# A change to a kernel

A Trainium2 kernel in Tile. Each change is traced through the code before it is run; then its result is given, and at the end why.

## The inputs

From the reference program:

~~~python
D_MODEL = 1024
BATCH = 1
SEQ = 2048
DEPTH = 1
CTX_LEN = 256
GRID_W = 64
ROPE_THETA = 10000.0
Q_BLOCK = 128
LN_EPS = 1e-5
RMS_EPS = 1e-6
SUBLN_EPS = 1e-5
MLA_HEADS = 8
MLA_NOPE = 64
MLA_ROPE = 32
MLA_V = 64
MLA_Q_LORA = 384
MLA_KV_LORA = 256
MLA_WIDTH = MLA_HEADS * MLA_V
MLA_SCALE = (MLA_NOPE + MLA_ROPE) ** -0.5
DIFF_HEADS = 4
DIFF_HD = 64
DIFF_WIDTH = DIFF_HEADS * 2 * DIFF_HD
DIFF_SCALE = DIFF_HD ** -0.5
IN_SPLITS = (
    MLA_Q_LORA,
    MLA_KV_LORA,
    MLA_ROPE,
    MLA_WIDTH,
    DIFF_WIDTH,
    DIFF_WIDTH,
    DIFF_WIDTH,
    DIFF_WIDTH,
    2 * D_MODEL,
)
N_IN = sum(IN_SPLITS)
IN_OFFSETS = tuple(int(o) for o in np.cumsum(IN_SPLITS)[:-1])
ALPHA = (2 * DEPTH) ** 0.25
BETA = (8 * DEPTH) ** -0.25
kernel_name = "hybrid_mla_diffattn_dit_layer"
_drawn_inputs = setup_inputs
def setup_inputs(seed: int = 0) -> dict:
    key = jax.random.key(seed)
    ks = jax.random.split(key, 20)
    nrm = lambda k, shape, s: jax.random.normal(k, shape, jnp.float32) * s
    L, D = DEPTH, D_MODEL
    return {
        "x": nrm(ks[0], (BATCH, SEQ, D), 1.0),
        "c": nrm(ks[1], (BATCH, D), 1.0),
        "ctx": nrm(ks[2], (BATCH, CTX_LEN, D), 1.0),
        "c_ctx": nrm(ks[3], (D,), 1.0),
        "w_mod": nrm(ks[4], (L, D, 3 * D), 0.5 * D ** -0.5),
        "b_mod": nrm(ks[5], (L, 3 * D), 0.01),
        "w_in": nrm(ks[6], (L, D, N_IN), D ** -0.5),
        "mla_q_norm": 1.0 + nrm(ks[7], (L, MLA_Q_LORA), 0.01),
        "mla_kv_norm": 1.0 + nrm(ks[8], (L, MLA_KV_LORA), 0.01),
        "w_uq": nrm(ks[9], (L, MLA_Q_LORA, MLA_HEADS * (MLA_NOPE + MLA_ROPE)), MLA_Q_LORA ** -0.5),
        "w_ukv": nrm(ks[10], (L, MLA_KV_LORA, MLA_HEADS * (MLA_NOPE + MLA_V)), MLA_KV_LORA ** -0.5),
        "diff_lambda": nrm(ks[11], (L, 4, DIFF_HD), 0.1),
        "diff_subln": 1.0 + nrm(ks[12], (L, 2 * DIFF_HD), 0.01),
        "w_oa": nrm(ks[13], (L, MLA_WIDTH, D), BETA * MLA_WIDTH ** -0.5),
        "w_ob": nrm(ks[14], (L, DIFF_WIDTH, D), BETA * DIFF_WIDTH ** -0.5),
        "w_out": nrm(ks[15], (L, D, D), BETA * D ** -0.5),
        "ln_g": 1.0 + nrm(ks[16], (L, D), 0.01),
        "ln_b": nrm(ks[17], (L, D), 0.01),
    }
def setup_inputs(seed=0):
    import zlib
    import numpy as np
    out = dict(_drawn_inputs(seed))
    spreads = {}
    factors = {'ctx': 8.0,
     'c_ctx': 8.0,
     'b_mod': 8.0,
     'mla_q_norm': 8.0,
     'mla_kv_norm': 8.0,
     'w_uq': 8.0,
     'w_ukv': 6.794,
     'diff_lambda': 8.0,
     'diff_subln': 64.0,
     'w_oa': 6.748,
     'ln_g': 31.871,
     'ln_b': 32.84,
     'w_ob': 3.148}
    for name, (base, spread) in spreads.items():
        noise = np.random.default_rng([zlib.crc32(name.encode()), seed]).standard_normal(out[name].shape)
        drawn = base * np.exp(spread * noise) if base else spread * noise
        out[name] = __import__('jax').numpy.asarray(drawn.astype(out[name].dtype))
    for name, factor in factors.items():
        out[name] = (out[name] * factor).astype(out[name].dtype)
    return out
~~~

## The kernel

This version passes the check below. Parts that the changes do not touch are left out, as marked.

~~~python
import math
from contextlib import ExitStack
import concourse.bass as bass
import concourse.tile as tile
from concourse import mybir
from concourse.masks import make_identity
from concourse._compat import with_exitstack
F32 = mybir.dt.float32
F32R = mybir.dt.float32r
F16 = mybir.dt.float16
I32 = mybir.dt.int32
AF = mybir.ActivationFunctionType
ALU = mybir.AluOpType
PSUM = bass.MemoryType.PSUM
DRAM = bass.MemoryType.DRAM
P = 128
D = 1024
NL = 2048
NC = 256
NT = NL + NC
KT = D // P
NKT = NT // P
H = 8
G = 4
LN_EPS = 1e-5
RMS_EPS = 1e-6
SUB_EPS = 1e-5
MLA_SCALE = 96.0 ** -0.5
DIFF_SCALE = 64.0 ** -0.5
LAM_INIT = 0.8 - 0.6 * math.exp(0.0)
ALPHA = 2.0 ** 0.25
PSC = 16384.0
LN_PSC = math.log(PSC)
VSC = 16384.0
WJ = 4
TBB = 1
STB = 3
BTB = 8
TPB = 4
FILL = (0.45, 0.6)
NG = 21
FK = 4
FO = 512
FB = 1
WZ0 = 1
WZT = 2
RB = 2
YR = 2
LOADC = 0.15
LEAD = 1
SPN = 3
ACC0 = 1.0
O_CQ, O_CKV, O_KR, O_GA, O_DQ, O_DK, O_DV, O_GD, O_MG = (
    0, 384, 640, 672, 1184, 1696, 2208, 2720, 3232)
MASK8 = [i ^ 8 for i in range(32)]
MASK16 = [i ^ 16 for i in range(32)]
@with_exitstack
def layer_kernel(ctx: ExitStack, tc: tile.TileContext, x, c, ctxt, c_ctx, w_mod, b_mod, w_in,
                 mla_q_norm, mla_kv_norm, w_uq, w_ukv, diff_lambda, diff_subln, w_oa, w_ob, w_out,
                 ln_g, ln_b, rope_m, rope_d, out):
    nc = tc.nc
    pe, dve, act, pool, sp = nc.tensor, nc.vector, nc.scalar, nc.gpsimd, nc.sync
    LQ = act
    x, ctxt = x[0], ctxt[0]
# ... lines 65 to 67 left out
    cp = ctx.enter_context(tc.tile_pool(name="consts", bufs=1))
    dr = ctx.enter_context(tc.tile_pool(name="scratch", bufs=1, space=DRAM))
    def dram(name, shape, dt):
        return dr.tile(shape, dt, tag=name, name=name)
# ... lines 72 to 76 left out
    kn_s = [dram(f"kn{t}", [P, 2, NT], F32) for t in range(4)]
    kr_s = dram("kr", [32, 2, NT], F32)
    dq_s = [dram(f"dq{g}", [64, 2, 2, NL], F32) for g in range(G)]
    dk_s = [dram(f"dk{g}", [2, 64, 2, NT], F32) for g in range(G)]
    oa_s = [[dram(f"oa{h}_{u}", [2, 64, 256], F32) for u in range(8)] for h in range(H)]
    od_s = dram("od", [P, G, NL], F32)
    gt_s = dram("gt", [P, 24, NL], F32)
    va_s = dram("va", [P, H // 2, NKT, P], F32)
    vd_s = dram("vd", [P, G, NKT, P], F32)
    y_s = [dram(f"y{b}", [P, KT, 256], F32) for b in range(8)]
    gr_s = dram("gr", [1, D], F32)
    ident = cp.tile([P, P], F32, tag="ident", name="ident")
    make_identity(nc, ident)
    ones = cp.tile([P, P], F32, tag="ones", name="ones")
    pool.memset(ones, 1.0)
    ones_r = cp.tile([P, P], F32R, tag="ones_r", name="ones_r")
    act.copy(ones_r, ones)
    def split(t32, hi, lo, eng_hi=act, eng_lo=dve):
        if eng_hi is act:
            act.copy(hi, t32)
        else:
            eng_hi.tensor_copy(hi, t32)
        eng_lo.tensor_tensor(lo, t32, hi.bitcast(F32) if hi.dtype == F32R else hi, op=ALU.subtract)
    def mm3(ps, w, m, first, last):
        (wh, wl), (mh, ml) = w, m
        pe.matmul(ps, wh, mh, start=first, stop=False)
        pe.matmul(ps, wh, ml, start=False, stop=False)
        pe.matmul(ps, wl, mh, start=False, stop=last)
    def rsqrt(tp, ms, n):
        r = tp.tile([P, 8], F32, tag="rs", name="rs_r", bufs=3)[:, :n]
        act.activation(r, ms, AF.Sqrt)
        dve.reciprocal(r, r)
        q = tp.tile([P, 8], F32, tag="rs", name="rs_q", bufs=3)[:, :n]
        dve.tensor_tensor(q, r, r, op=ALU.mult)
        dve.tensor_tensor(q, q, ms, op=ALU.mult)
        dve.tensor_scalar(q, q, -0.5, 1.5, op0=ALU.mult, op1=ALU.add)
        dve.tensor_tensor(q, q, r, op=ALU.mult)
        return q
    def row_rsqrt(tp, ps, s2, cnt, eps):
        parts = [tp.tile([P, 256], F32R, tag="t", name="s2p") for _ in range(2)]
        split(s2, parts[0], parts[1])
        for l in range(2):
            pe.matmul(ps, ones_r, parts[l], start=(l == 0), stop=(l == 1))
        ms, r, q = [tp.tile([P, 256], F32, tag="t", name=nm) for nm in ("ms", "rr", "rq")]
        dve.tensor_scalar(ms, ps, 1.0 / cnt, eps, op0=ALU.mult, op1=ALU.add)
        act.activation(r, ms, AF.Abs_reciprocal_sqrt)
        dve.tensor_tensor(q, r, r, op=ALU.mult)
        dve.scalar_tensor_tensor(q, q, -0.5, ms, op0=ALU.mult, op1=ALU.mult)
        dve.scalar_tensor_tensor(q, q, 1.5, r, op0=ALU.add, op1=ALU.mult)
        return q
    def rdma(o, i):
        return sp.dma_start(o.bitcast(F32) if o.dtype == F32R else o, i.bitcast(F32) if i.dtype == F32R else i)
    cols = cp.tile([P, 22], F32, tag="cols", name="cols")
    s1, shf = [[cp.tile([P, 2, 2], F32, tag=f"{nm}{jj}", name=f"{nm}{jj}") for jj in range(4)] for nm in ("s1", "shf")]
    sc = cp.tile([P, KT, 2], F32, tag="sc", name="sc")
    lamc = cp.tile([P, 4], F32, tag="lamc", name="lamc")
    subc = cp.tile([P, 1], F32, tag="subc", name="subc")
    vmax = cp.tile([P, 2, 36], F32, tag="vmax", name="vmax")
    pool.memset(vmax, 0.0)
    vsc = cp.tile([P, 4], F32, tag="vsc", name="vsc")
    zs = [cp.tile([P, 2, H + G], F32, tag=f"zs{u}", name=f"zs{u}") for u in range(8)]
    wi = w_in.rearrange("(j p) n -> p j n", p=P)
    with ExitStack() as st:
        ps_t = st.enter_context(tc.tile_pool(name="ppt", bufs=2, space=PSUM))
        ps_b = st.enter_context(tc.tile_pool(name="ppb", bufs=2, space=PSUM))
        ps_p = st.enter_context(tc.tile_pool(name="ppp", bufs=4, space=PSUM))
        hf_p = st.enter_context(tc.tile_pool(name="pxf", bufs=2, side="right"))
        xp = st.enter_context(tc.tile_pool(name="px", bufs=5, side="right"))
        rp = st.enter_context(tc.tile_pool(name="pwr", bufs=2, side="right"))
        wp = st.enter_context(tc.tile_pool(name="pww", bufs=2, side="right"))
        hp0 = st.enter_context(tc.tile_pool(name="ph0", bufs=1))
        mst = ExitStack()
        sp0 = mst.enter_context(tc.tile_pool(name="pm0", bufs=1))
        mp = mst.enter_context(tc.tile_pool(name="pm1", bufs=8))
        cc = sp0.tile([P, 2, KT], F32, tag="cc", name="cc")
        sp.dma_start(cc[:, 0, :], c[0].rearrange("(p j) -> p j", j=KT))
        sp.dma_start(cc[:, 1, :], c_ctx.rearrange("(p j) -> p j", j=KT))
        th = sp0.tile([P, 2, KT], F32, tag="th", name="th")
# ... lines 155 to 157 left out
        sc32 = sp0.tile([P, KT, 32], F32, tag="sc32", name="sc32")
        pool.memset(sc32, 0.0)
        dve.tensor_copy(sc32[:, :, 0:2], sc)
        rows = sp0.tile([22, P], F32, tag="rows", name="rows")
# ... lines 162 to 165 left out
        pr = ps_t.tile([P, 512], F32, tag="pt", name="pr")
# ... lines 167 to 169 left out
        lb = sp0.tile([P, 4, 64], F32, tag="lb", name="lb")
        act.dma_start(lb, diff_lambda[0].rearrange("a b -> (a b)").partition_broadcast(P))
        lpr = sp0.tile([P, 2, 64], F32, tag="lpr", name="lpr")
        dve.tensor_tensor(lpr, lb[:, 0:4:2, :], lb[:, 1:4:2, :], op=ALU.mult)
        lsum = sp0.tile([P, 2], F32, tag="lsum", name="lsum")
        dve.tensor_reduce(lsum, lpr, axis=mybir.AxisListType.X, op=ALU.add)
        lex = sp0.tile([P, 4], F32, tag="lex", name="lex")
# ... lines 177 to 181 left out
        dve.tensor_scalar(lamc[:, 2:3], lamc[:, 1:2].bitcast(I32), -math.log(2.0) * 2.0 ** -23,
                          math.log(2.0) * (127 + 15) - 0.15, op0=ALU.mult, op1=ALU.add)
        wm = w_mod.rearrange("(p j) n -> p j n", j=KT)
        sel = sp0.tile([P, 2], F32, tag="sel", name="sel")
        dve.tensor_reduce(sel, ident.rearrange("p (k r) -> p r k", r=32)[:, 0:2, :], axis=mybir.AxisListType.X, op=ALU.add)
        mrow = sp0.tile([P, 2048], F32, tag="mrow", name="mrow")
        def modulation(jj):
            pm = ps_b.tile([P, 512], F32, tag="pb", name="pm")
            for e in range(2):
                q = 4 * e + jj
                cs = slice(q * 256, (q + 1) * 256)
                wmt = mp.tile([P, KT, 256], F32, tag="wmt", name="wmt")
                sp.dma_start(wmt, wm[:, :, cs])
                pq = ps_p.tile([P, 512], F32, tag="pp", name="pq")
                for j in range(KT):
                    r0 = j % 4 * 32
                    pe.matmul(pq[r0:r0 + 32, :256], sc32[:, j, :], wmt[:, j, :], start=(j < 4), stop=(j >= 4))
                act.copy(mrow[:, cs], pq[:, :256])
                for a in range(2):
                    t = 2 * q + a
                    pe.matmul(pm[:, 2 * (2 * e + a):2 * (2 * e + a) + 2], mrow[:, t * P:(t + 1) * P], sel, start=True, stop=True)
            pmv = pm[:, :8].rearrange("p (t i) -> p t i", i=2)
            for e, dst in enumerate((shf[jj], s1[jj])):
                c0 = 8 * e + 2 * jj
                dve.tensor_tensor(dst, pmv[:, 2 * e:2 * e + 2, :], cols[:, c0:c0 + 2].unsqueeze(2).broadcast_to((P, 2, 2)), op=ALU.add)
            dve.tensor_scalar(s1[jj], s1[jj], 1.0, None, op0=ALU.add)
        hts = {}
        last_x = [None]
        def load_x(bi):
            src = x[(bi - 1) * 512:bi * 512, :] if bi > 0 else ctxt
            xt = []
            for r in range(4 if bi > 0 else 2):
                t = xp.tile([P, D], F32, tag="xt", name="xt")
                last_x[0] = sp.dma_start(t, src[r * P:(r + 1) * P, :]).ins
                xt.append(t)
            return xt
        def build_h(bi, xt, jj):
            lat = bi > 0
            i = 0 if lat else 1
            n = 512 if lat else 256
            slot = 0 if not lat else 1 + (bi - 1) % 2
            h = (hp if lat else hp0).tile([P, 2, 2, n], F32R, tag=f"hT{slot}_{jj}", name=f"hT{bi}_{jj}")
            for a in range(2):
                j = 2 * jj + a
                pt = ps_t.tile([P, 512], F32, tag="pt", name="pt")
                for r in range(n // P):
                    pe.transpose(pt[:, r * P:(r + 1) * P], xt[r][:, j * P:(j + 1) * P], ident)
                hf = hf_p.tile([P, 512], F32, tag="hf", name="hf")
                scale, shift = s1[jj][:, a, i:i + 1], shf[jj][:, a, i:i + 1]
                act.activation(h[:, 0, a, :], pt[:, :n], AF.Identity, bias=shift, scale=scale)
                dve.tensor_scalar(hf[:, :n], pt[:, :n], scale, shift, op0=ALU.mult, op1=ALU.add)
                (dve if a else pool).tensor_tensor(h[:, 1, a, :], hf[:, :n], h[:, 0, a, :].bitcast(F32), op=ALU.subtract)
            hts.setdefault(bi, []).append(h)
        def build_all(bi):
            xt = load_x(bi)
            for jj in range(4):
                build_h(bi, xt, jj)
        ready = {}
        def weights(c0, m):
            if c0 in ready:
                return ready.pop(c0)
            w, nj, mt = [], WJ * P // max(m, P), max(m, P)
            for j0 in range(0, KT, nj):
                raw = rp.tile([P, nj, mt], F32, tag="raw", name="raw", bufs=2 * KT // WJ)
                sp.dma_start(raw[:, :, :m], wi[:, j0:j0 + nj, c0:c0 + m])
                hl = [wp.tile([P, nj, mt], F32R, tag=f"w{i}", name=f"w{i}", bufs=2 * KT // WJ) for i in range(2)]
                split(raw[:, :, :m], hl[0][:, :, :m], hl[1][:, :, :m] if m >= P else hl[0][:, :, m:2 * m], eng_lo=pool)
                w += [[t[:, j, :] for t in hl] for j in range(nj)]
            return w
        xt0 = load_x(0)
# ... lines 252 to 258 left out
        bw = st.enter_context(tc.tile_pool(name="bw", bufs=1))
        bt = st.enter_context(tc.tile_pool(name="bt", bufs=BTB))
        sq = st.enter_context(tc.tile_pool(name="pst", bufs=STB))
        tp = st.enter_context(tc.tile_pool(name="pt_", bufs=TPB))
        hp = st.enter_context(tc.tile_pool(name="ph", bufs=1))
        csp = st.enter_context(tc.tile_pool(name="pcs", bufs=2))
        def project(w, bi, m, sub):
            n = 512 if bi > 0 else 256
            pp = ps_p.tile([P, 512], F32, tag="pp", name="pp")
            for j in range(KT):
                h = hts[bi][j // 2][:, :, j % 2, :]
                first, last = j == 0, j == KT - 1
                if m == P:
                    mm3(pp[:, :n], w[j], (h[:, 0], h[:, 1]), first, last)
                elif m < P:
                    for l in ((0, 1) if first else (1, 0)):
                        pe.matmul(pp[:(2 - l) * m, :n], w[j][0][:, :(2 - l) * m], h[:, l],
                                  start=(first and l == 0), stop=(last and l == 0))
            if m > P:
                for r in range(2):
                    ts = slice((2 * sub + r) * P, (2 * sub + r + 1) * P)
                    for j in range(KT):
                        h = hts[bi][j // 2][:, :, j % 2, ts]
                        mm3(pp[:, r * m:(r + 1) * m], (h[:, 0], h[:, 1]), w[j], j == 0, j == KT - 1)
                n = 256
            return pp, n, (256 + (bi - 1) * 512 if bi > 0 else 0) + sub * 256, (bi - 1) * 512
        def roped(tpool, pp, m, n, mask, tb):
            sh = tpool.tile([P, n], F32, tag="t", name="sh")
            qa = tpool.tile([P, n], F32, tag="t", name="qa")
            dve.stream_shuffle(sh[:m], pp[:m, :n], mask)
            dve.tensor_tensor(qa[:m], pp[:m, :n], tb[:m, 0, :], op=ALU.mult)
            pool.tensor_tensor(sh[:m], sh[:m], tb[:m, 1, :], op=ALU.mult)
            dve.tensor_tensor(qa[:m], qa[:m], sh[:m], op=ALU.add)
            return qa
        def paired(tiles, blocks):
            while tiles:
# ... lines 295 to 297 left out
                for bi in blocks:
                    if bi not in hts:
                        build_all(bi)
                    for (c0, m, done), w in zip(pair, ws):
                        if bi > 0 or not (c0 < O_CKV or O_DQ <= c0 < O_DK):
                            for sub in range(2 if m > P and bi > 0 else 1):
                                done(bi, *project(w, bi, m, sub))
                yield
        def tiles_c():
            def done(dst, k_side):
                def f(bi, pp, n, k0, i0):
                    o = csp.tile([P, 512], F32, tag="o", name="o")
                    act.copy(o[:, :n], pp[:, :n])
                    c0 = k0 if k_side else i0
                    sp.dma_start(dst[:, c0:c0 + n], o[:, :n])
                return f
            return ([(O_CKV + t * P, P, done(ckv_s[t], True)) for t in range(2)] +
                    [(O_CQ + t * P, P, done(cq_s[t], False)) for t in range(3)])
        def tiles_qk(blocks):
            b0 = max(blocks[0], 1)
            td = sq.tile([P, 2, 1024], F32, tag="td", name="td", bufs=1)
            sp.dma_start(td, rope_d[:, :, (b0 - 1) * 512:(b0 + 1) * 512])
            def done(t):
                m = P if t >= 0 else 32
                def f(bi, pp, n, k0, i0):
                    s = sq.tile([P, 2, 512], F32R, tag="st", name="st")
                    src = pp
                    if t < 0:
                        src = tp.tile([P, n], F32, tag="t", name="krl")
                        act.copy(src[:m], pp[m:2 * m, :n])
                        dve.tensor_tensor(src[:m], src[:m], pp[:m, :n], op=ALU.add)
                    if bi > 0:
                        if t >= 0:
                            tb = td[:, :, (bi - b0) * 512:(bi - b0 + 1) * 512]
                        else:
                            tb = sq.tile([32, 2, 512], F32, tag="st", name="tbk")
                            sp.dma_start(tb, rope_m[0:32, :, i0:i0 + 512])
                        src = roped(tp, src, m, 512, MASK16 if t >= 0 else MASK8, tb)
                    split(src[:m, :n], s[:m, 0, :n], s[:m, 1, :n])
                    if t < 0:
                        rdma(kr_s[:, :, k0:k0 + n], s[:m, :, :n])
                        return
                    for a in range(2):
                        sa = s[a * 64:(a + 1) * 64, :, :n]
                        if t < 4:
                            rdma(dk_s[t][:, :, a, k0:k0 + n].rearrange("l d n -> d l n"), sa)
                        else:
                            rdma(dq_s[t - 4][:, a, :, i0:i0 + n], sa)
                return f
            return ([(O_KR, 32, done(-1))] + [(O_DK + t * P, P, done(t)) for t in range(4)] +
                    [(O_DQ + t * P, P, done(4 + t)) for t in range(4)])
        def abs_max(kind, col, pp):
            dve.tensor_reduce(vmax[:, kind, col:col + 1], pp, axis=mybir.AxisListType.X, op=ALU.max,
                              apply_absolute_value=True)
        def tiles_v():
            def done(t):
                def f(bi, pp, n, k0, i0):
                    abs_max(1, t // 2 * 9 + k0 // 256, pp)
                    o = csp.tile([P, 512], F32, tag="o", name="ov")
                    act.copy(o, pp)
                    for r in range(2):
                        sp.dma_start(vd_s[:, t:t + 2, k0 // P + r, :], o[:, r * 256:(r + 1) * 256].rearrange("p (t d) -> p t d", d=P))
                return f
            return [(O_DV + t * P, 2 * P, done(t)) for t in (0, 2)]
        def tiles_gates():
            def done(t):
                def f(bi, pp, n, k0, i0):
                    o = csp.tile([P, 512], F32, tag="o", name="o")
                    act.activation(o, pp, AF.Tanh, scale=0.5)
                    if t < 8:
                        dve.scalar_tensor_tensor(o, o, 1.0, pp, op0=ALU.add, op1=ALU.mult)
                    sp.dma_start(gt_s[:, t, i0:i0 + 512], o)
                return f
            return [(O_GA + t * P if t < 4 else O_GD + (t - 4) * P, P, done(t)) for t in range(24)]
        wuq = [bw.tile([P, 3, 768], F32R, tag=f"wuq{i}", name=f"wuq{i}") for i in range(2)]
        wkv = [bw.tile([P, 2, 1024], F32R, tag=f"wkv{i}", name=f"wkv{i}") for i in range(2)]
        def up_weights():
            for k in range(2):
                raw = xp.tile([P, D], F32, tag="xt", name="rawk")
                src = w_ukv[k * P:(k + 1) * P, :].rearrange("p (h d) -> p h d", h=H)
                sp.dma_start(raw[:, :512].rearrange("p (h d) -> p h d", h=H), src[:, :, 0:64])
                sp.dma_start(raw[:, 512:].rearrange("p (h d) -> p h d", h=H), src[:, :, 64:128])
                split(raw, wkv[0][:, k, :], wkv[1][:, k, :], eng_lo=pool)
            for k in range(3):
                raw = xp.tile([P, D], F32, tag="xt", name="rawq")
                src = w_uq[k * P:(k + 1) * P, :].rearrange("p (h d) -> p h d", h=H)
                sp.dma_start(raw[:, :512].rearrange("p (h d) -> p h d", h=H), src[:, :, 0:64])
                sp.dma_start(raw[:, 512:768].rearrange("p (h d) -> p h d", h=H), src[:, :, 64:96])
                split(raw[:, :768], wuq[0][:, k, :], wuq[1][:, k, :], eng_lo=pool)
        def normed(ui):
            lat = ui > 0
            k0, i0 = ui * 256, (ui - 1) * 256
            cn = []
            for lo_k, hi_k, src, c0 in ((3, 5, ckv_s, k0), (0, 3, cq_s, i0)):
                if lo_k == 0 and not lat:
                    continue
                nk = hi_k - lo_k
                cf = [bt.tile([P, 256], F32, tag="t", name="cf") for _ in range(nk)]
                s2 = []
                for k in range(nk):
                    sp.dma_start(cf[k], src[k][:, c0:c0 + 256])
                    s2.append(bt.tile([P, 256], F32, tag="t", name="s2"))
                    act.activation(s2[k], cf[k], AF.Square)
                    if k > 0:
                        dve.tensor_tensor(s2[0], s2[0], s2[k], op=ALU.add)
                pr = ps_t.tile([P, 512], F32, tag="pt", name="prow")
                r = row_rsqrt(bt, pr[:, :256], s2[0], P * nk, RMS_EPS)
                ck = []
                for k in range(nk):
                    if k % 2 == 0:
                        cp2 = xp.tile([P, 2, 2, 256], F32R, tag="xt", name="cn")
                    ck.append(cp2[:, :, k % 2, :])
                    dve.scalar_tensor_tensor(cf[k], cf[k], cols[:, 16 + lo_k + k:17 + lo_k + k], r,
                                             op0=ALU.mult, op1=ALU.mult)
                    split(cf[k], ck[k][:, 0, :], ck[k][:, 1, :], eng_lo=pool)
                cn.append(ck)
            return cn
        def up(ui, cn):
            lat = ui > 0
            k0, i0 = ui * 256, (ui - 1) * 256
            def two(wt, nk, ck, c0):
                pb = ps_b.tile([P, 2, 256], F32, tag="pb", name="pb")
                for a in range(2):
                    for k in range(nk):
                        cs = slice(c0 + a * P, c0 + (a + 1) * P)
                        mm3(pb[:, a, :], (wt[0][:, k, cs], wt[1][:, k, cs]), (ck[k][:, 0, :], ck[k][:, 1, :]),
                            k == 0, k == nk - 1)
                return pb
            for tt in range(2):
                pb = two(wkv, 2, cn[0], tt * 256)
                s = sq.tile([P, 2, 2, 256], F32R, tag="st", name="kst")
# ... lines 429 to 431 left out
            for a in range(2):
                pb = ps_b.tile([P, 512], F32, tag="pb", name="pbv")
# ... lines 434 to 437 left out
                o = csp.tile([P, 512], F32, tag="o", name="vo")
                act.copy(o, pb)
                sp.dma_start(va_s[:, :, ui * 2 + a, :], o.rearrange("p (h d) -> p h d", d=P))
            if not lat:
                return
            tb = bt.tile([P, 2, 256], F32, tag="tb", name="tb", bufs=TBB)
            sp.dma_start(tb, rope_m[:, :, i0:i0 + 256])
            for tt in range(3):
                pb = two(wuq, 3, cn[1], tt * 256)
                s = sq.tile([P, 2, 2, 256], F32R, tag="st", name="qst")
                if tt < 2:
                    split(pb, s[:, 0], s[:, 1])
                    for a in range(2):
                        rdma(qn_s[2 * tt + a][:, :, i0:i0 + 256], s[:, :, a, :])
                    continue
                for a in range(2):
                    qa = roped(bt, pb[:, a, :], P, 256, MASK8, tb)
                    split(qa, s[:, 0, a], s[:, 1, a])
                    rdma(qr_s[a][:, :, i0:i0 + 256], s[:, :, a, :])
        def value_scale(kind):
            vm = bt.tile([P, 256], F32, tag="t", name="vm")
            dve.tensor_reduce(vm[:, 0:1], vmax[:, kind, :], axis=mybir.AxisListType.X, op=ALU.max)
            pvm = ps_t.tile([1, 512], F32, tag="pt", name="pvm")
            pe.transpose(pvm[:, :P], vm[:, 0:1], ident)
            vrow = bt.tile([1, 256], F32, tag="t", name="vrow")
            dve.tensor_reduce(vrow[:, 0:1], pvm[:, :P], axis=mybir.AxisListType.X, op=ALU.max)
            dve.tensor_scalar(vrow[:, 0:1], vrow[:, 0:1], 1e-30, 1.0 / VSC, op0=ALU.max, op1=ALU.mult)
            dve.tensor_copy(vrow[:, 1:2], vrow[:, 0:1])
            pvb = ps_t.tile([P, 512], F32, tag="pt", name="pvb")
            pe.matmul(pvb[:, 0:2], ones[0:1, :], vrow[:, 0:2], start=True, stop=True)
            act.copy(vsc[:, 2 + kind:3 + kind], pvb[:, 0:1])
            dve.reciprocal(vsc[:, kind:kind + 1], vsc[:, 2 + kind:3 + kind])
        def residual_gate():
            for hf in range(2):
                ga = tp.tile([P, 512], F32, tag="t", name="ga")
                for q in range(4):
                    wmt = xp.tile([P, KT, P], F32, tag="xt", name="wmg")
                    sp.dma_start(wmt, wm[:, :, 2048 + (4 * hf + q) * P:2048 + (4 * hf + q + 1) * P])
                    gq = ga[:, q * P:(q + 1) * P]
                    for j in range(KT):
                        if j == 0:
                            dve.tensor_scalar(gq, wmt[:, j, :], sc[:, j, 0:1], None, op0=ALU.mult)
                        else:
                            dve.scalar_tensor_tensor(gq, wmt[:, j, :], sc[:, j, 0:1], gq, op0=ALU.mult, op1=ALU.add)
                pg = ps_t.tile([1, 512], F32, tag="pt", name="pg")
                pe.matmul(pg, ones[:, 0:1], ga, start=True, stop=True)
                grow = bt.tile([1, 512], F32, tag="tb", name="grow", bufs=TBB)
                sp.dma_start(grow, b_mod[2048 + hf * 512:2560 + hf * 512].rearrange("(o n) -> o n", o=1))
                dve.tensor_tensor(grow, pg, grow, op=ALU.add)
                dve.tensor_scalar(grow, grow, 0.25, None, op0=ALU.mult)
                sp.dma_start(gr_s[:, hf * 512:(hf + 1) * 512], grow)
        def run(tiles, blocks, ups=()):
            ups = list(ups)
            cn = normed(ups[0]) if ups else None
            for _ in paired(tiles, blocks):
                if ups:
                    nx = normed(ups[1]) if len(ups) > 1 else None
                    up(ups.pop(0), cn)
                    cn = nx
        run(tiles_c(), (0, 1, 2))
        up_weights()
        run(tiles_qk((0, 1, 2)), (0, 1, 2), range(5))
        run(tiles_v(), (0, 1, 2))
        residual_gate()
        run(tiles_gates(), (1, 2))
        run(tiles_c(), (3, 4))
        for bi, jj in ((b, j) for b in (3, 4) for j in range(4)):
            with tc.issue_after(last_x[0]):
                rdma(hT_s[bi - 3][:, :, 2 * jj:2 * jj + 2, :], hts[bi][jj])
        qk = tiles_qk((3, 4))
        run(tiles_v(), (3, 4), range(5, 7))
        run(qk[:4], (3, 4), range(7, 9))
        value_scale(1)
        run(qk[4:] + tiles_gates()[NG:], (3, 4))
        value_scale(0)
    with ExitStack() as st:
        kp, qp_, vp = {}, {}, {}
        kp[1] = st.enter_context(tc.tile_pool(name="ck1", bufs=3))
        qp_[1] = st.enter_context(tc.tile_pool(name="cq1", bufs=1))
        vr = st.enter_context(tc.tile_pool(name="cvr", bufs=2))
        vp[1] = st.enter_context(tc.tile_pool(name="cv1", bufs=1))
        kp[0] = st.enter_context(tc.tile_pool(name="ck0", bufs=3))
        qp_[0] = st.enter_context(tc.tile_pool(name="cq0", bufs=2))
        spool = st.enter_context(tc.tile_pool(name="cs", bufs=5))
        sm = st.enter_context(tc.tile_pool(name="csm", bufs=12))
        vp[0] = st.enter_context(tc.tile_pool(name="cv0", bufs=1))
        op_ = st.enter_context(tc.tile_pool(name="co", bufs=1))
        ptp = st.enter_context(tc.tile_pool(name="cpt", bufs=4))
        p16 = st.enter_context(tc.tile_pool(name="c16", bufs=4))
        fh = st.enter_context(tc.tile_pool(name="fh", bufs=4, side="right"))
        fr = st.enter_context(tc.tile_pool(name="fr", bufs=FB, side="right"))
        fw = st.enter_context(tc.tile_pool(name="fw", bufs=FB, side="right"))
        fo = st.enter_context(tc.tile_pool(name="fo", bufs=1, side="right"))
        ps_s = st.enter_context(tc.tile_pool(name="cps", bufs=3, space=PSUM))
        ps_f = st.enter_context(tc.tile_pool(name="cpf", bufs=1, space=PSUM))
        ps_o = st.enter_context(tc.tile_pool(name="cpo", bufs=1, space=PSUM))
        lq = [sp]
        def ldma(o, i):
            lq[0].dma_start(o.bitcast(F32) if o.dtype == F32R else o, i.bitcast(F32) if i.dtype == F32R else i)
        def gate_weights(t, j0):
            c0 = O_GA + t * P if t < 4 else O_GD + (t - 4) * P
            w = [fw.tile([P, FK, P], F32R, tag=f"w{i}", name=f"fw{i}") for i in range(2)]
            raw = fr.tile([P, FK, P], F32, tag="raw", name="fraw")
            lq[0].dma_start(raw, wi[:, j0:j0 + FK, c0:c0 + P])
            split(raw, w[0], w[1], eng_lo=pool)
            return w
        def gate_units():
            ws = []
            for b in range(2, 4):
                hs = []
                for jj in range(4):
                    h = fh.tile([P, 2, 2, 512], F32R, tag="h", name="fhT")
# ... lines 550 to 558 left out
                for t in range(NG):
                    pp = ps_f.tile([P, 512], F32, tag="pf", name="pf")
# ... lines 561 to 569 left out
                    for c0 in range(0, 512, FO):
                        o = fo.tile([P, FO], F32, tag="fo", name="fo")
# ... lines 572 to 580 left out
        def after(ins):
            return tc.issue_after(ins) if ins is not None else ExitStack()
        def fill(n):
            acc[0] += n
            while acc[0] >= 1.0:
                with after(mark[0]), tc.high_priority(offset=-2000):
                    acc[0] -= next(filler, 1.0)
        def softmax_tile(qk, ks, scale, shift, zsum):
            s = spool.tile([P, NT], F32, tag="s", name="s")
            z = sm.tile([P, 4], F32, tag="z", name="z")
            for g in range(3):
                ps = ps_s.tile([P, 1024], F32, tag="ps", name="ps")
# ... lines 593 to 610 left out
        def new_pts():
            return [ptp.tile([P, 2, 9, 2, P], F16, tag="pt", name="pt") for _ in range(2)]
        def transposed(pts, i, s, shared):
            for e in range(2):
                hl = p16.tile([P, 2, 1152], F16, tag="hl", name="hl")
                se = s[:, e * 1152:(e + 1) * 1152]
                act.copy(hl[:, 0], se)
                (dve if shared and e else pool).tensor_tensor(hl[:, 1], se, hl[:, 0], op=ALU.subtract)
                sp.dma_start_transpose(pts[e][:, :, :, i, :].rearrange("p l k q -> p (l k) q"),
                                       hl.rearrange("p l n -> p (l n)"))
        def pt_part(pts, kt, l):
            return pts[kt // 9][:, l, kt % 9].rearrange("p i q -> p (i q)")
        def av_end(po, dst):
            o = op_.tile([P, 256], F32, tag="o", name="o")
            dve.tensor_copy(o, po)
            LQ.dma_start(dst, o)
        def diff_av(pts, vv, dst, parts):
            po = ps_o.tile([P, 256], F32, tag="po", name="po")
            for kt in range(NKT):
                for i, (w, l) in enumerate(((0, 0), (0, 1), (1, 0))):
                    pe.matmul(po, vv[:, w, kt, :], pt_part(pts, kt, l), start=(kt == 0 and i == 0),
                              stop=(kt == NKT - 1 and i == 2))
                if (kt + 1) * parts % NKT < parts and kt < NKT - 1:
                    yield
            av_end(po, dst)
        def mla_av(pts, vv, dst):
            po = ps_o.tile([P, 256], F32, tag="po", name="po")
            def high(kts):
                for kt in kts:
                    pe.matmul(po, vv[:, kt, :], pt_part(pts, kt, 0), start=(kt == 0), stop=(kt == NKT - 1))
            def low(kts):
                for kt in kts:
                    c0 = kt % 2 * 64
                    pe.matmul(po[c0:c0 + 64], vv[:, kt, 0:64], pt_part(pts, kt, 1), start=False, stop=False)
# ... lines 645 to 650 left out
        def load_q(kind, h, u):
            q0 = u * 256
            if kind == 0:
                qt = qp_[0].tile([P, 2, 256], F32R, tag="q0", name="q0")
                ldma(qt[0:64], qn_s[h // 2][(h % 2) * 64:(h % 2) * 64 + 64, :, q0:q0 + 256])
                ldma(qt[64:96], qr_s[h // 4][(h % 4) * 32:(h % 4) * 32 + 32, :, q0:q0 + 256])
            else:
                qt = qp_[1].tile([P, 2, 2, 256], F32R, tag="q1", name="q1")
                for e in range(2):
                    ldma(qt[e * 64:(e + 1) * 64], dq_s[h][:, :, :, q0:q0 + 256])
            return qt
        def mla_soft(h, u, qt, ks, pts):
            for i in range(2):
                qs = qt[0:96, :, i * P:(i + 1) * P]
                k_hi, k_lo = (lambda k: k[0:96, 0, :]), (lambda k: k[0:96, 1, :])
                s = softmax_tile([(qs[:, 0, :], k_hi), (qs[:, 0, :], k_lo), (qs[:, 1, :], k_hi)], ks, MLA_SCALE, LN_PSC,
                                 zs[u][:, i, h:h + 1])
                transposed(pts, i, s, n_ >= len(units) - 2)
                yield
        def diff_soft(h, u, qt, ks, pts):
            for i in range(2):
                def scores(m, shift, zsum):
                    qs = qt[:, m, :, i * P:(i + 1) * P]
                    km = (lambda k: k[:, m, :])
                    return softmax_tile([(qs[:, 0, :], km), (qs[:, 1, :], km)], ks, DIFF_SCALE, shift, zsum)
# ... lines 676 to 678 left out
                w = sm.tile([P, 3], F32, tag="w", name="w")
# ... lines 680 to 685 left out
        def load_k(kind, h):
            ks = []
            for g in range(3):
                k = kp[kind].tile([P, 2, 768], F32R, tag=f"k{kind}", name=f"k{kind}")
                cs = slice(g * 768, (g + 1) * 768)
                if kind == 0:
                    ldma(k[0:64], kn_s[h // 2][(h % 2) * 64:(h % 2) * 64 + 64, :, cs])
                    ldma(k[64:96], kr_s[:, :, cs])
                else:
                    ldma(k, dk_s[h][:, :, :, cs].rearrange("l d m n -> (l d) m n"))
                ks.append(k)
            return ks
        def load_v(kind, h):
            sv = vsc[:, kind:kind + 1]
            if kind == 0:
                vt = vp[0].tile([P, NKT, P], F16, tag="va", name="va")
                hi, lo = vt[:, :, 0:64], vt[:, :, 64:128]
                src = va_s[:, h // 2, :, (h % 2) * 64:(h % 2) * 64 + 64]
            else:
                vt = vp[1].tile([P, 2, NKT, P], F16, tag="vd", name="vd")
# ... lines 706 to 708 left out
            for t in range(0, NKT, nt):
                raw = vr.tile([P, nt, 64 * (1 + kind)], F32, tag="vr", name="vraw")
# ... lines 711 to 719 left out
        LAG = 4
        PRE = 0
# ... lines 722 to 749 left out
                def job(parts, kind=kind, h=h, u=u, pts=pts):
                    c0 = u * 256
                    if u == 0:
                        vs_[kind] = load_v(kind, h)
                    vv = vs_[kind]
                    if kind == 0:
                        return mla_av(pts, vv, oa_s[h][u].rearrange("l d q -> (l d) q"))
                    return diff_av(pts, vv, od_s[:, h, c0:c0 + 256], parts)
# ... lines 758 to 760 left out
    with ExitStack() as st:
        def pool_(es, name, bufs, side=None):
            return es.enter_context(tc.tile_pool(name=name, bufs=bufs, side=side))
        ip = pool_(st, "e1i", 2, "right")
        tp = pool_(st, "e1t", 3, "right")
        ups = [pool_(st, "e1u0", KT, "right")]
        wzp = pool_(st, "ewz", 1, "right")
        rp = pool_(st, "er", RB, "right")
        ps_z0 = st.enter_context(tc.tile_pool(name="e2p0", bufs=1, space=PSUM))
        def split_row(name, src, k, cs, p, raws, gate=None):
            w = [p.tile([P, cs.stop - cs.start], F32R, tag=f"{name}{i}", name=f"{name}{i}") for i in range(2)]
            for c0 in range(cs.start, cs.stop, 512):
                raw = raws[0].tile([P, 512], F32, tag=raws[1], name="rawe")
                sp.dma_start(raw, src[k * P:(k + 1) * P, c0:c0 + 512])
                if gate is not None:
                    pool.tensor_tensor(raw, raw, gate[:, c0:c0 + 512], op=ALU.mult)
                split(raw, *(t[:, c0 - cs.start:c0 - cs.start + 512] for t in w))
            return w
        with ExitStack() as s1_:
# ... lines 780 to 783 left out
            ps_y = s1_.enter_context(tc.tile_pool(name="e1p", bufs=4, space=PSUM))
            ps_r = s1_.enter_context(tc.tile_pool(name="e1pr", bufs=1, space=PSUM))
            def gated(b):
                cs = slice(b * 256, (b + 1) * 256)
                od = ip.tile([P, G, 256], F32, tag="od", name="od", bufs=1)
                rdma(od, od_s[:, :, cs])
                gt = ip.tile([P, KT, 256], F32, tag="g", name="g", bufs=1)
                rdma(gt, gt_s[:, 0:KT, cs])
                pss = ps_r.tile([P, 512], F32, tag="r", name="pss")
                for i in range(8):
                    if i % 4 == 0:
                        s2 = ip.tile([P, 2, 256], F32, tag="s2", name="s2", bufs=1)
                        act.activation(s2, od[:, i // 2:i // 2 + 2, :], AF.Square)
                    pe.matmul(pss[:, i:i + 1], s2[:, i // 2 % 2, (i % 2) * P:(i % 2 + 1) * P], ones[:, 0:1], start=True, stop=True)
                rz = tp.tile([P, 2, H + G], F32, tag="rz", name="rz", bufs=2)
# ... lines 799 to 801 left out
                cd = tp.tile([P, 8], F32, tag="cd", name="cd", bufs=2)
                dve.tensor_copy(cd.rearrange("p (g i) -> p i g", i=2), rz[:, :, H:])
                ms = tp.tile([P, 8], F32, tag="ms", name="ms", bufs=1)
# ... lines 805 to 810 left out
                for k in range(KT):
                    if k % 2 == 0:
                        pr = ps_r.tile([P, 2, 256], F32, tag="r", name="prow")
                        if k < 4:
                            zx = tp.tile([P, 2, 4, 64], F32, tag="zx", name="zx", bufs=1)
# ... lines 816 to 821 left out
                    uf = tp.tile([P, 256], F32, tag="t", name="uf")
                    if k < 4:
                        ab = ip.tile([P, 2, 256], F32, tag="ab", name="ab")
# ... lines 825 to 832 left out
                    u = ups[b % 2].tile([P, 2, 256], F32R, tag="u", name="u")
# ... lines 834 to 836 left out
            def wo_half(hf):
                return [split_row(f"wo{hf}{k}", w_oa if k < 4 else w_ob, k % 4, slice(hf * 512, (hf + 1) * 512), wpb if hf else wpa[k >= 6],
                                  (ups[hf], "u")) for k in range(KT)]
# ... lines 840 to 842 left out
            for b in range(8):
                cs = slice(b * 256, (b + 1) * 256)
                us, nxt = nxt, (gated(b + 1) if b < 7 else None)
                if b == WZ0:
                    gb = wzp.tile([P, D], F32, tag="gb", name="gb")
                    rdma(gb, gr_s[0].partition_broadcast(P))
                    wz = []
                for t in range(KT):
                    mg = gp.tile([P, 2, 256], F32, tag="mg", name="mg")
# ... lines 852 to 855 left out
                    py = ps_y.tile([P, 2, 256], F32, tag="py", name="py")
# ... lines 857 to 862 left out
                    y = gp.tile([P, 256], F32, tag="y", name="y")
                    pool.tensor_tensor(y, mg[:, 0, :], mg[:, 1, :], op=ALU.add)
                    rdma(y_s[b][:, t, :], y)
        yp = st.enter_context(tc.tile_pool(name="e2y", bufs=3))
        yr = st.enter_context(tc.tile_pool(name="e2r", bufs=YR))
        xp = st.enter_context(tc.tile_pool(name="e2x", bufs=3))
        cb = st.enter_context(tc.tile_pool(name="e2c", bufs=1))
        sm = st.enter_context(tc.tile_pool(name="e2s", bufs=4))
        zp = st.enter_context(tc.tile_pool(name="e2z", bufs=3))
        ps_z = st.enter_context(tc.tile_pool(name="e2p", bufs=3, space=PSUM))
        bc = cb.tile([P, 2, D], F32, tag="bc", name="bc")
        sp.dma_start(bc[:, 0, :], ln_g[0].partition_broadcast(P))
        sp.dma_start(bc[:, 1, :], ln_b[0].partition_broadcast(P))
        NTT = NL // P
        for t in range(NTT):
            y = ip.tile([P, 2, KT, P], F32R, tag="g", name="yt0", bufs=1) if t == 0 else \
                yp.tile([P, 2, KT, P], F32R, tag="y", name="yt")
            raw = ip.tile([P, KT, P], F32, tag="ab", name="yr0") if t == 0 else yr.tile([P, KT, P], F32, tag="yr", name="yr")
            sp.dma_start(raw, y_s[t // 2][:, :, t % 2 * P:(t % 2 + 1) * P])
            split(raw, y[:, 0], y[:, 1])
            xt = ip.tile([P, D], F32, tag="od", name="xt0", bufs=1) if t == 0 else xp.tile([P, D], F32, tag="x", name="xt")
            sp.dma_start(xt, x[t * P:(t + 1) * P, :])
            pz = (ps_z if t % 4 else ps_z0).tile([P, 2, 512], F32, tag="pz", name="pz")
            z = zp.tile([P, D], F32, tag="z", name="z")
            bs = sm.tile([P, 2, 6], F32, tag="bs", name="bs")
# ... lines 888 to 899 left out
            mv = sm.tile([P, 2], F32, tag="mv", name="mv")
            dve.bn_aggr(mv, bs)
            ve = sm.tile([P, 1], F32, tag="ve", name="ve")
# ... lines 903 to 911 left out
_INS = ['x', 'c', 'ctx', 'c_ctx', 'w_mod', 'b_mod', 'w_in', 'mla_q_norm', 'mla_kv_norm', 'w_uq', 'w_ukv',
        'diff_lambda', 'diff_subln', 'w_oa', 'w_ob', 'w_out', 'ln_g', 'ln_b']
_OUTS = [((1, NL, D), 'float32')]
# ... lines 915 to 918 left out
    def table(dim):
        half = dim // 2
        nf = half // 2
        inv = (np.float32(10000.0) ** (-np.arange(nf, dtype=np.float32) / np.float32(nf))).astype(np.float32)
        res = np.zeros((P, 2, NL), np.float32)
        for p in range(P):
            d = p % dim
            ang = (pos[d // half] * inv[d % nf]).astype(np.float32).astype(np.float64)
            res[p, 0] = np.cos(ang)
            res[p, 1] = np.sin(ang) * (-1.0 if d % half < nf else 1.0)
        return res
    return table(32), table(64)
def kernel(**inputs):
# ... lines 932 to 939 left out
    for name, a in given:
        a = _np.ascontiguousarray(a)
        arrays[f"in_{name}_dram"] = a
        args.append(nc.dram_tensor(f"in_{name}_dram", a.shape, _mybir.dt.from_np(a.dtype), kind="ExternalInput").ap())
    for i, (shape, dtype) in enumerate(_OUTS):
        dt = _mybir.dt.from_np(_np.dtype(dtype))
        args.append(nc.dram_tensor(f"out_{i}_dram", shape, dt, kind="ExternalOutput").ap())
# ... lines 947 to 951 left out
~~~

## The check

Each version is built for the chip and then run in the instruction-level simulator with its race detector on. The run must end, and the outputs must be finite and agree with the reference within bounds. A version can fail by a data race, a semaphore race, a deadlock, NaN or inf, wrong values, a read of memory that it has not written, or a refusal by the build. The simulator fills memory that was never written with NaN and refuses most reads of bytes that still belong to an earlier tile. Tile gives a tile its slot at its first write; tiles of one tag take their slots in the order in which the code first writes them, while other ready work may be reordered; a deadlock over slots is found when the kernel is built. The race detector takes semaphore waits and drains, with what follows from them, as order. Queue order serves between TensorE's matmuls and transposes, except in the row-tile case below; on another engine it does not order a compute instruction's write after an earlier compute instruction's read, whatever the distance. It also counts as data races, when nothing orders them, two engines on one PSUM bank and 32-partition quadrant, reads included; two matmuls from different row tiles of one tiling mode into one bank and quadrant; and two Pool instructions in which different Q7 cores both read or both write the same 16 partitions, the cores being counted from each operand's start partition. A wait on an engine's compute instruction covers its earlier compute instructions. Most reads of SBUF or PSUM bytes last written under another tensor's name are refused, padding included.

## Change 1, to the kernel above

~~~diff
--- before.py
+++ after.py
@@ -34,6 +34,7 @@
 VSC = 16384.0
 WJ = 4
 TBB = 1
+RWB = 3
 STB = 3
 BTB = 8
 TPB = 4
@@ -240,12 +241,15 @@
         def weights(c0, m):
             if c0 in ready:
                 return ready.pop(c0)
-            w, nj, mt = [], WJ * P // max(m, P), max(m, P)
+            w, nj, mt = [], WJ if m <= P else WJ // 2, max(m, P)
             for j0 in range(0, KT, nj):
-                raw = rp.tile([P, nj, mt], F32, tag="raw", name="raw", bufs=2 * KT // WJ)
-                sp.dma_start(raw[:, :, :m], wi[:, j0:j0 + nj, c0:c0 + m])
+                raw = rp.tile([P, nj, mt], F32, tag="raw", name="raw", bufs=RWB)
+                mc = min(m, 2 * P)
+                sp.dma_start(raw[:, :, :mc], wi[:, j0:j0 + nj, c0:c0 + mc])
+                if m > mc:
+                    sp.dma_start(raw[:, :, mc:m], wi[:, j0:j0 + nj, O_KR:O_KR + m - mc])
                 hl = [wp.tile([P, nj, mt], F32R, tag=f"w{i}", name=f"w{i}", bufs=2 * KT // WJ) for i in range(2)]
-                split(raw[:, :, :m], hl[0][:, :, :m], hl[1][:, :, :m] if m >= P else hl[0][:, :, m:2 * m], eng_lo=pool)
+                split(raw, hl[0], hl[1], eng_lo=pool)
                 w += [[t[:, j, :] for t in hl] for j in range(nj)]
             return w
         xt0 = load_x(0)
@@ -270,18 +274,10 @@
                 first, last = j == 0, j == KT - 1
                 if m == P:
                     mm3(pp[:, :n], w[j], (h[:, 0], h[:, 1]), first, last)
-                elif m < P:
-                    for l in ((0, 1) if first else (1, 0)):
-                        pe.matmul(pp[:(2 - l) * m, :n], w[j][0][:, :(2 - l) * m], h[:, l],
-                                  start=(first and l == 0), stop=(last and l == 0))
-            if m > P:
-                for r in range(2):
-                    ts = slice((2 * sub + r) * P, (2 * sub + r + 1) * P)
-                    for j in range(KT):
-                        h = hts[bi][j // 2][:, :, j % 2, ts]
-                        mm3(pp[:, r * m:(r + 1) * m], (h[:, 0], h[:, 1]), w[j], j == 0, j == KT - 1)
-                n = 256
-            return pp, n, (256 + (bi - 1) * 512 if bi > 0 else 0) + sub * 256, (bi - 1) * 512
+                else:
+                    ts = slice(sub * P, (sub + 1) * P)
+                    mm3(pp[:, :m], (h[:, 0, ts], h[:, 1, ts]), w[j], first, last)
+            return pp, n, (256 + (bi - 1) * 512 if bi > 0 else 0) + sub * P, (bi - 1) * 512
         def roped(tpool, pp, m, n, mask, tb):
             sh = tpool.tile([P, n], F32, tag="t", name="sh")
             qa = tpool.tile([P, n], F32, tag="t", name="qa")
@@ -300,7 +296,7 @@
                         build_all(bi)
                     for (c0, m, done), w in zip(pair, ws):
                         if bi > 0 or not (c0 < O_CKV or O_DQ <= c0 < O_DK):
-                            for sub in range(2 if m > P and bi > 0 else 1):
+                            for sub in range(1 if m == P else 4 if bi > 0 else 2):
                                 done(bi, *project(w, bi, m, sub))
                 yield
         def tiles_c():
@@ -318,25 +314,12 @@
             td = sq.tile([P, 2, 1024], F32, tag="td", name="td", bufs=1)
             sp.dma_start(td, rope_d[:, :, (b0 - 1) * 512:(b0 + 1) * 512])
             def done(t):
-                m = P if t >= 0 else 32
                 def f(bi, pp, n, k0, i0):
                     s = sq.tile([P, 2, 512], F32R, tag="st", name="st")
                     src = pp
-                    if t < 0:
-                        src = tp.tile([P, n], F32, tag="t", name="krl")
-                        act.copy(src[:m], pp[m:2 * m, :n])
-                        dve.tensor_tensor(src[:m], src[:m], pp[:m, :n], op=ALU.add)
                     if bi > 0:
-                        if t >= 0:
-                            tb = td[:, :, (bi - b0) * 512:(bi - b0 + 1) * 512]
-                        else:
-                            tb = sq.tile([32, 2, 512], F32, tag="st", name="tbk")
-                            sp.dma_start(tb, rope_m[0:32, :, i0:i0 + 512])
-                        src = roped(tp, src, m, 512, MASK16 if t >= 0 else MASK8, tb)
-                    split(src[:m, :n], s[:m, 0, :n], s[:m, 1, :n])
-                    if t < 0:
-                        rdma(kr_s[:, :, k0:k0 + n], s[:m, :, :n])
-                        return
+                        src = roped(tp, pp, P, 512, MASK16, td[:, :, (bi - b0) * 512:(bi - b0 + 1) * 512])
+                    split(src[:, :n], s[:, 0, :n], s[:, 1, :n])
                     for a in range(2):
                         sa = s[a * 64:(a + 1) * 64, :, :n]
                         if t < 4:
@@ -344,7 +327,7 @@
                         else:
                             rdma(dq_s[t - 4][:, a, :, i0:i0 + n], sa)
                 return f
-            return ([(O_KR, 32, done(-1))] + [(O_DK + t * P, P, done(t)) for t in range(4)] +
+            return ([(O_DK + t * P, P, done(t)) for t in range(4)] +
                     [(O_DQ + t * P, P, done(4 + t)) for t in range(4)])
         def abs_max(kind, col, pp):
             dve.tensor_reduce(vmax[:, kind, col:col + 1], pp, axis=mybir.AxisListType.X, op=ALU.max,
@@ -352,13 +335,25 @@
         def tiles_v():
             def done(t):
                 def f(bi, pp, n, k0, i0):
-                    abs_max(1, t // 2 * 9 + k0 // 256, pp)
+                    abs_max(1, t // 2 * NKT + k0 // P, pp[:, :256])
                     o = csp.tile([P, 512], F32, tag="o", name="ov")
-                    act.copy(o, pp)
-                    for r in range(2):
-                        sp.dma_start(vd_s[:, t:t + 2, k0 // P + r, :], o[:, r * 256:(r + 1) * 256].rearrange("p (t d) -> p t d", d=P))
+                    m = 256 if t else 288
+                    act.copy(o[:, :m], pp[:, :m])
+                    sp.dma_start(vd_s[:, t:t + 2, k0 // P, :], o[:, :256].rearrange("p (t d) -> p t d", d=P))
+                    if t:
+                        return
+                    pk = ps_t.tile([32, 512], F32, tag="pt", name="pk")
+                    pe.transpose(pk[:, :P], o[:, 256:288], ident)
+                    src = pk
+                    if bi > 0:
+                        tb = bt.tile([32, 2, P], F32, tag="t", name="tbk")
+                        sp.dma_start(tb, rope_m[0:32, :, k0 - NC:k0 - NC + P])
+                        src = roped(bt, pk, 32, P, MASK8, tb)
+                    s = bt.tile([32, 2, P], F32R, tag="t", name="krs")
+                    split(src[:32, :P], s[:, 0, :], s[:, 1, :])
+                    rdma(kr_s[:, :, k0:k0 + P], s)
                 return f
-            return [(O_DV + t * P, 2 * P, done(t)) for t in (0, 2)]
+            return [(O_DV, 2 * P + 32, done(0)), (O_DV + 2 * P, 2 * P, done(2))]
         def tiles_gates():
             def done(t):
                 def f(bi, pp, n, k0, i0):
~~~

### Trace

1. Hunks in order.
 - `RWB = 3`: depth of tag `raw`.
 - `weights`: for m > P, `nj` = 2; `raw` has RWB slots; a second DMA fills columns 256:288 from `O_KR`; the split covers whole tiles.
 - `project`: m != P gives one 128-token product in `pp[:, :m]`; offset `sub * P`.
 - `paired`: sub count is 4 (2 for block 0).
 - `tiles_qk.done`: the `t < 0` branch goes.
 - `tiles_qk` list: the `O_KR` entry goes, leaving eight entries.
 - `tiles_v`: `vmax` column `t // 2 * NKT + k0 // P`; new `pk` in `ps_t`, `tbk` and `krs` in `bt` tag `t`; `kr_s` is written here; widths are 288 and 256.

2. Weights. For m = 288, `raw` is [P, 2, 288], 2304 B. The DMAs write 0:256 and 256:288, so the full split reads only written bytes. For m = 256 and m = 128, `mc` equals m and covers all of `raw`. Slots: 3 x 2304 = 6912 B against 8192. `w0` and `w1`: 8 x 2304 = 18432 against 16384. Net growth is 768 B; the total cannot be formed from the printed lines. Each `raw` is released by its own split, so three slots make no cycle. One m = 288 call takes four `w0` tiles in `2 * KT // WJ` = 4 slots, as the 256-wide case did.

3. Projection. Is the contraction legal? Stationary `h[:, 0, ts]` is 128 by 128, moving `w[j]` is 128 by 288, and the output is 1152 B per partition inside one bank. Block 0 has 256 tokens and subs 0, 1. Blocks 1 to 4 take subs 0 to 3 of 512 tokens. `first` and `last` bracket j = 0 and 7 of one group per bank. Closed.

4. Offsets. Block 0: k0 = 0, 128. Block 1: 256, 384, 512, 640. Block 4 ends at 1792 + 384 = 2176, and 2176 / 128 = 17. Columns reach 18 + 17 = 35, and `vmax` has 36 per kind. `vd_s` index `k0 // P` covers 0 to 17. Rope columns `k0 - NC` run 0 to 1920 + 128 = 2048. All in range.

5. The rotary key. `act.copy(o[:, :m], pp[:, :m])` writes 256:288 when t = 0, before the transpose reads it. `pe.transpose(pk[:, :P], o[:, 256:288], ident)` gives 32 partitions by 128, matching `pk`. DVE and ACT may read PSUM; the Pool multiply in `roped` takes `sh` and `tb`, both SBUF. The Trainium skill's PSUM page forbids simultaneous same-bank engine access, but `pk`'s readers lie in one tile, whose accesses the framework serialises. `tbk` and `krs` are 1024 B, equal to a `t` slot. `kr_s` is filled for all 18 column groups by the two `tiles_v` runs. Closed.

6. Slots of `bt` tag `t`. One call takes `tbk`, `sh`, `qa`, `krs`: four of BTB = 8, none held for a later call. `normed`'s temporaries end inside `normed`. No cycle appears.

7. Removed list entry: what else counted it? `run` advances `up` once per yield of `paired`: `if ups:` then `up(ups.pop(0), cn)`. Nothing after the loop drains the rest. The call is `run(tiles_qk((0, 1, 2)), (0, 1, 2), range(5))`, unchanged. The number of yields therefore decides whether units 0 to 4 all run.

8. How many yields? The grouping lines in `paired` are left out, so their rule is inferred only from printed uses. `for (c0, m, done), w in zip(pair, ws)` handles a group. For m = 128 each weight takes two `w0` tiles, and four slots hold exactly two weights. A 256-wide weight takes four tiles, so it must be alone; the two `tiles_v` entries then give two yields, exactly matching `range(5, 7)`. Before the change nine qk entries gave five groups in twos (or one narrow entry and four pairs), exactly `range(5)`. Now there are eight 128-wide entries: (DK0, DK1), (DK2, DK3), (DQ0, DQ1), (DQ2, DQ3), four yields.

9. Run it. Before the loop, `normed(0)`. Yield 1: `normed(1)`, `up(0)`. Yield 2: `normed(2)`, `up(1)`. Yield 3: `normed(3)`, `up(2)`. Yield 4: `normed(4)`, `up(3)`, leaving `ups` = [4]. The generator ends, and `up(4)` is never issued. Later ranges are 5 to 6 and 7 to 8, so neither repeats 4. The slice `qk[:4]` still gives two yields, enough for `range(7, 9)`; `qk[4:]` plus three gates carries no ups.

10. Who reads unit 4's bytes? `up(4)` would write `va_s[:, :, 8, :]` and `va_s[:, :, 9, :]`, `kn_s` columns 1024:1280, and `qn_s`, `qr_s` columns 768:1024. `load_k(0, h)` at g = 1 loads columns 768:1536 of `kn_s` through `ldma(k[0:64], kn_s[...][:, :, cs])`, so it reads 1024:1280 for every head. `load_q` at u = 3 reads `qn_s` 768:1024. No other printed line writes those ranges. They are scratch bytes never written, which the simulator holds as NaN.

11. Could the removed key entry leave a different hole? `kr_s` is filled as in step 5, and all four DK tiles run for blocks 3 and 4 through `qk[:4]`. That side closes.

12. Weighing. Arithmetic, layout and slots of the new key path hold. The lost yield is independent of schedule: if 128-wide entries go in twos, unit 4 is missing in every run, and attention first meets it as a read of unwritten scratch; NaN would only follow. The remaining doubt is the unseen grouping rule: if it took entries singly, eight yields would suffice and the version would pass. The forecast is a read of never-written memory.

Verdict before the run: it reads memory that it has not written, or goes out of bounds (chance of passing: 14 in 100).

### Result

The version produced NaN or inf.

~~~text
NonfiniteError: va_152 has 16384 nan elements, 33.33333333333333%
~~~

## Trying a fix

Step 9 found it: `up(4)` is never issued. Step 10's `va_s` tiles 8 and 9 match the message: 49152 elements are 128 x 6 x 64, likely one `load_v` read of tiles 6 to 11, and 16384 are 128 x 2 x 64. Leftover units need draining in `run`.

~~~diff
--- before.py
+++ after.py
@@ -490,4 +490,8 @@
                     up(ups.pop(0), cn)
                     cn = nx
+            while ups:
+                nx = normed(ups[1]) if len(ups) > 1 else None
+                up(ups.pop(0), cn)
+                cn = nx
         run(tiles_c(), (0, 1, 2))
         up_weights()
~~~

After four yields `ups` is [4] and `cn` holds `normed(4)`, so the drain issues `up(4)` and fills `va_s` tiles 8 and 9 with its keys and queries. Blocks 0 to 2 already supply columns 1024:1280. Other calls gain the same guard and repeat no unit. No tile or slot is added. The remaining risk is a fault in the new key path that the NaN hid; it weighs less than the fit of the numbers. Chance of passing: 86 in 100.

The patched version passed the check.

The run confirms that the drain closes the fault and that no second fault stops this version; it was not run on a chip. The added loop does nothing when `ups` is empty, so the pass also shows that a unit was left over. It cures the fault for any grouping in the left-out lines. In program order `up(4)` now follows `up(3)` with no group between. "No tile or slot is added" is half false: no slot is, but `up(4)` allocates its tiles. The reading of the message as one `load_v` read rests on left-out lines and is marked likely. Every call of `run` is covered.

## Why change 1 failed

The rule is printed in `run`: one `up` per yield of `paired`, and nothing after the loop to issue the rest. Before the change the nine entries, likely taken in twos, gave as many yields as units, and only that match protected them. The NaN fill is the simulator's. A chip would be harmed too: attention would read whatever that DRAM held, so results would be wrong (not run).

The trace in hindsight. The forecast had the right cause, and missed only how it would show. Steps 7 to 10 decided it and hold. Step 12 is false in "NaN would only follow": the message reports NaN, with no earlier refusal. Net growth of 768 B, column 35 of 36, and 2304 B tiles recount correctly. Step 8 rested on the left-out grouping lines, inferred from slot counts; the result fits four yields and settles the doubt that entries might go singly, since eight yields would have issued all five units. The trace named no second fault, and the patched version leaves the new key path as it was and passes.

To carry over. When a change removes or merges entries of a list whose iteration also paces other work, count the yields against the work queued on them and check whether anything drains the remainder.
